# Two-layer decoder step with gated convolution, windowed attention and feed-forward blocks

A Trainium2 kernel in raw Bass, and a series of changes to it. Each change is traced through the code, then its result is given.

The kernel carries 1024 prompt tokens and 8 sample tokens, held in `X`, through a convolution layer and an attention layer, each followed by a feed-forward block, and then through a final norm. The sync engine loads weight tiles into two `RAW` slots, and gpsimd splits each into a high and a low part in `W`, so that a float32r matmul runs as the three `PASSES`. In attention the tensor engine makes scores, transposes and head sums for 32 `UNITS`, the scalar engine makes exponentials and high parts, the vector engine makes maxima, reciprocals and low parts, and gpsimd scales `PX`. Small buffers such as `SMALL`, `PX` and most PSUM banks are reused every second unit. All order between engines comes from semaphores, and most of the wait values are kept by `Count` objects.

## The inputs

The reference program's inputs, by name, type and shape:

~~~text
x_prompt: float32 [1, 1024, 1024]
x_sample: float32 [8, 1, 1024]
state_conv: float32 [1, 8, 30, 1024]
cache_k: float32 [1, 8, 128, 4, 64]
cache_v: float32 [1, 8, 128, 4, 64]
state_ffn: float32 [2, 8, 2, 2816]
norm_mix: float32 [2, 1024]
norm_ffn: float32 [2, 1024]
norm_final: float32 [1024]
conv_w_pw1: float32 [1, 1024, 2048]
conv_b_pw1: float32 [1, 2048]
conv_w_dw: float32 [1, 31, 1024]
conv_b_dw: float32 [1, 1024]
conv_ln_g: float32 [1, 1024]
conv_ln_b: float32 [1, 1024]
conv_w_pw2: float32 [1, 1024, 1024]
conv_b_pw2: float32 [1, 1024]
attn_w_qkv: float32 [1, 1024, 1536]
attn_sinks: float32 [1, 16]
attn_w_o: float32 [1, 1024, 1024]
ffn_w_in: float32 [2, 1024, 5632]
ffn_w_dw: float32 [2, 3, 2816]
ffn_b_dw: float32 [2, 2816]
ffn_w_down: float32 [2, 2816, 1024]
~~~

## The kernel

This version passes the check below. Parts that the changes do not touch are left out, as marked.

~~~python
from contextlib import ExitStack, contextmanager
import numpy as np
import concourse.bass as bass
from concourse import mybir
F32 = mybir.dt.float32
F32R = mybir.dt.float32r
ALU = mybir.AluOpType
ACT = mybir.ActivationFunctionType
AX = mybir.AxisListType.X
P = 128
D = 1024
KT = D // P
SEQ = 1024
NS = 8
T = SEQ + NS
NCH = 3
CH = T // NCH
BANK = 512
NB = SEQ // P
F = 2816
FT = F // P
CW = 31
HIST = CW - 1
NT = 10
NLATE = 3
NTA = 7
K_TILE = (6, 0)
HD = 64
GROUP = 4
NH = 16
NKV = 4
ROT = HD // 4
WIN = 128
EPS = 1e-6
SCALE = HD ** -0.5
MASKED = -1e30
PADK = P + T
WKC = HIST + T
WKP = -(-WKC // 8) * 8
R_MIX, R_FFN, R_FIN, R_B1, R_DW, R_BDW, R_LNG, R_LNB, R_B2 = 0, 2, 4, 5, 7, 38, 39, 40, 41
NPAR = 42
FR_W, FR_B, FR_ST, NFR = 0, 3, 4, 20
C_ID, C_ONE, C_PERM, C_SEL = 0, 128, 256, 384
NCONST = 392
# ... lines 45 to 69 left out
    def __init__(self):
        self.n, self.turn = 0, 0
    def up(self):
        self.n += 1
        return 1
    def next(self, by=1):
        self.n += by
        return self.at()
    def at(self, back=0):
        assert self.n - back > 0, "no wait is for less than one signal"
        return self.turn + (self.n - back)
    def due(self, back=0):
        return self.n - back > 0
# ... lines 83 to 93 left out
def build(nc, a):
    ctx = ExitStack()
    with ctx:
        def sb(name, shape, dt=F32, stack=ctx):
            return stack.enter_context(nc.sbuf_tensor(name, shape, dt))
        def sem(name):
            return ctx.enter_context(nc.semaphore(name))
        X = sb("X", [P, KT, T])
        W = sb("W", [P, 2, 2, D], F32R)
        RAW = sb("RAW", [P, 2, D])
        CST = sb("CST", [P, NCONST])
        PAR = sb("PAR", [P, KT, NPAR])
        FPAR = sb("FPAR", [P, FT, 2 * NFR])
        TOK = sb("TOK", [P, 4, NB + 1])
        CKEEP = sb("CKEEP", [P, KT, HIST + NS])
        NSINK = sb("NSINK", [P, NH])
        SINKC = sb("SINKC", [NH, 2])
        EPSC = sb("EPSC", [P, 1])
        SMALL = sb("SMALL", [P, 2, 7, GROUP])
        with ExitStack() as s:
            sb("skip_tiles_0_1", [P, 2, WKP], F32, s)
            GSPLIT = sb("GSPLIT", [P, 2, WKP], F32R, s)
            sb("skip_tile_4", [P, WKP], F32, s)
            DIAGB = sb("DIAGB", [P, 2, NT - NTA, P], F32R, s)
            sb("skip_tiles_6_8", [P, 4 * WKP - 2 * (NT - NTA) * P], F32, s)
            DIAGA = sb("DIAGA", [P, 2, NTA, P], F32R, s)
        WK = sb("WK", [P, 9, WKP])
        GKEEP = sb("GKEEP", [P, 2, FT, 2 + NS])
        PBLK = sb("PBLK", [P, NS, NS, NH])
        TAPLO = WK[:, 6, 256:256 + KT * NT].rearrange("p (m k) -> p m k", m=KT)
        TAPHI = GSPLIT[:, 0, 0:KT * NT].rearrange("p (m k) -> p m k", m=KT)
        sb("diagonals_end", [P, max(0, 2 * NTA * P - 2 * FT * (2 + NS) - NS * NS * NH)])
        with ExitStack() as s:
            XIN = sb("XIN", [P, NB, D], F32, s)
        with ExitStack() as s:
            CONV = sb("CONV", [P, KT, T], F32, s)
        with ExitStack() as s:
            MID = sb("MID", [P, 2, 2, T], F32R, s)
        with ExitStack() as s:
            YOUT = sb("YOUT", [P, NB, D], F32, s)
        QA = sb("QA", [P, 2, GROUP, T])
        with ExitStack() as s:
            H = sb("H", [P, 2, KT, T], F32R, s)
        KR = sb("KR", [P, 2, 2, PADK], F32R)
        VR = sb("VR", [P, 2, NB + 1, NKV * HD], F32R)
        MASK = sb("MASK", [P, 2, BANK], F32R)
        QS = sb("QS", [P, 2, 2, BANK], F32R)
        PX = sb("PX", [P, 2, GROUP, 2 * P])
        PT = sb("PT", [P, 2, 2, BANK], F32R)
        IDR = sb("IDR", [P, P], F32R)
        PS = ctx.enter_context(nc.psum_tensor("PS", [P, 8, BANK], F32))
        IDENT, ONES, PERM = (CST[:, c:c + P] for c in (C_ID, C_ONE, C_PERM))
        SEL = CST[:, C_SEL:C_SEL + NS]
        RS, ACC = WK[:, 0, 0:T], WK[:, 1, 0:T]
        SQ = [WK[:, 2, 0:T], WK[:, 3, 0:T]]
        COS, SIN = WK[:, 7, 0:T], WK[:, 8, 0:T]
        HISTORY = WK[:, 7:9, :].rearrange("p a n -> p (a n)")[:, 0:KT * NS * HIST]
        def chunks(ap):
            return ap.rearrange("p (c n) -> p c n", c=NCH)
        def par(m, r):
            if isinstance(m, int):
                return PAR[:, m, r:r + 1]
            return PAR[:, bass.ds(m, 1), r:r + 1].rearrange("p a b -> p (a b)")
        def fpar(f, r, n=1):
            if isinstance(f, int):
                return FPAR[:, f, r:r + n]
            return FPAR[:, bass.ds(f, 1), r:r + n].rearrange("p a b -> p (a b)")
        def tile(t, m, lo=0, hi=T):
            if isinstance(m, int):
                return t[:, m, lo:hi]
            return t[:, bass.ds(m, 1), lo:hi].rearrange("p a b -> p (a b)")
        def htile(part, m):
            if isinstance(m, int):
                return H[:, part, m, :]
            return H[:, part, bass.ds(m, 1), :].rearrange("p a b -> p (a b)")
# ... lines 169 to 207 left out
        s_conv = sem("conv_done")
        s_g = sem("gate_rows")
        s_t2 = sem("last_tap")
        s_gc = sem("gate_conv")
        s_silu = sem("silu_ready")
        s_m = sem("mid_ready")
        s_mh = sem("mid_hi")
        s_mid = sem("mid_split")
        s_heads = sem("heads_ready")
        s_kvh = sem("kv_hi")
        s_kv = sem("kv_ready")
        s_kvo = sem("kv_turned")
        s_kvr = sem("kv_rows_taken")
        s_qh = sem("q_hi")
        s_qs = sem("q_split")
        s_sc = sem("scores_done")
        s_nm = sem("negative_max")
        s_ex = sem("exp_done")
        s_pd = sem("inverse_sums_ready")
        s_pn = sem("probs_ready")
        s_pt = sem("probs_turned")
        s_pth = sem("probs_hi")
        s_ptl = sem("probs_split")
        s_pv = sem("heads_done")
        s_ov = sem("heads_taken")
        s_small = sem("small_values")
        s_svx = sem("sample_scores_shifted")
        s_sm = sem("sample_mm")
        s_sv = sem("sample_dve")
        s_sa = sem("sample_act")
        s_xg = sem("x_gained")
        s_st = sem("stores")
        up = "(k p) n -> p k n"
        w_pw1 = a["conv_w_pw1"][0].rearrange(up, p=P)
        w_pw2 = a["conv_w_pw2"][0].rearrange(up, p=P)
        w_qkv = a["attn_w_qkv"][0].rearrange(up, p=P)
        w_in = [a["ffn_w_in"][l].rearrange(up, p=P) for l in range(2)]
        w_dn = [a["ffn_w_down"][l].rearrange("(t p) n -> p t n", p=P) for l in range(2)]
        w_o = a["attn_w_o"][0].rearrange("(a h g d) n -> h d a g n", a=2, h=2, g=GROUP)
        acc_marks = []
        GROWS = [WK[:, 6:9, :].rearrange("p a n -> p (a n)"), WK[:, 0:3, :].rearrange("p a n -> p (a n)")]
        LNSQ = [WK[:, 2, 0:T], WK[:, 5, 0:T]]
        UNITS = [(n, p, hf) for n in range(NB) for p in range(2) for hf in range(2)]
        HEADS, KV_READY = 2 + 2 * KT, 5
        ROW_DMAS = 20
        STORES = 23
        block = ctx.enter_context(nc.Block())
        @block.sync
        def _(sp):
            ready = Count()
            n = [0]
            def load(src_halves, slot):
                if n[0] >= 2:
                    sp.wait_ge(s_w, ready.at(1))
                n[0] += 1
                for h, src in enumerate(src_halves):
                    dst = RAW[h * HD:(h + 1) * HD, slot, :]
                    dst = dst.rearrange("p (k n) -> p k n", k=src.shape[-2])
                    sp.dma_start(dst, src).then_inc(s_raw[slot], 16)
                ready.n += 1
            def halves(w, col):
                return [w[h * HD:(h + 1) * HD, :, bass.ds(col, P)] for h in range(2)]
            def down(l, i, half):
                return [w_dn[l][h * HD:(h + 1) * HD, bass.ds(i * 2, 2), half * BANK:(half + 1) * BANK]
                        for h in range(2)]
            def ffn(l):
                def gate(f, slot):
                    load(halves(w_in[l], f * P), slot)
                def upp(f, slot):
                    load(halves(w_in[l], f * P + F), slot)
# ... lines 278 to 299 left out
            vcol, kcol = (NH + NKV) * HD, NH * HD
            for j, col in enumerate([vcol, vcol + P, kcol, kcol + P]):
                load(halves(w_qkv, col), j % 2)
            with turns(sp, 0, KT // 2, {ready: 2}) as i:
                load(halves(w_qkv, i * 2 * P), 0)
                load(halves(w_qkv, i * 2 * P + P), 1)
            def wo(m, slot):
                sp.wait_ge(s_w, ready.at(1))
                for h in range(2):
                    for b in range(2):
                        dst = RAW[h * HD:(h + 1) * HD, slot, b * BANK:(b + 1) * BANK]
                        sp.dma_start(dst.rearrange("p (g n) -> p g n", g=GROUP),
                                     w_o[h, :, b, :, bass.ds(m * P, P)]).then_inc(s_raw[slot], 8 * 2)
                ready.n += 1
# ... lines 314 to 324 left out
            sp.wait_ge(s_st, 16 * STORES)
        @block.gpsimd
        def _(pool):
            started, ready, hi = Count(), Count(), Count()
            raw = [Count(), Count()]
            def split(slot, per, free):
                pool.wait_ge(s_raw[slot], raw[slot].next(per))
                if free:
                    pool.wait_ge(s_wstart, started.at())
                started.n += 1
                pool.sem_inc(s_go, 1)
                nc.gpsimd.tensor_copy(W[:, slot, 0, :], RAW[:, slot, :]).then_inc(s_hi, hi.up())
                pool.wait_ge(s_hi, hi.at())
                nc.gpsimd.tensor_tensor(W[:, slot, 1, :], RAW[:, slot, :],
                                                  W[:, slot, 0, :].bitcast(F32), ALU.subtract).then_inc(s_w, ready.up())
            def stretch(count, per=32):
                with turns(pool, 0, count // 2, {started: 2, ready: 2, hi: 2, raw[0]: per, raw[1]: per}):
                    split(0, per, True)
                    split(1, per, True)
            split(0, 32, False)
            split(1, 32, True)
            n_ffn = 3 * FT
            tt, cg = Count(), Count()
            def add_conv(i):
                pool.wait_ge(s_tt, tt.next())
                if tt.n > 1:
                    pool.wait_ge(s_cs, tt.at(1))
                nc.gpsimd.tensor_tensor(ACC, ACC, tile(CONV, i), ALU.add).then_inc(s_cs, 1)
            split(0, 32, True)
            split(1, 32, True)
            split(0, 32, True)
            split(1, 32, True)
            add_conv(0)
            with turns(pool, 3, KT, {started: 2, ready: 2, hi: 2, raw[0]: 32, raw[1]: 32, tt: 1}) as i:
                split(0, 32, True)
                split(1, 32, True)
                add_conv(i - 2)
            split(0, 32, True)
            add_conv(KT - 2)
            add_conv(KT - 1)
            split(1, 32, True)
            stretch(KT - 2 + n_ffn + 4 + KT)
            split(0, 64, True)
            for u, (n, p, hf) in enumerate(UNITS):
                pool.wait_ge(s_pd, u + 1)
                nc.gpsimd.tensor_tensor(PX[:, hf], PX[:, hf],
                                        SMALL[:, hf, 6, :].unsqueeze(2).broadcast_to((P, GROUP, 2 * P)),
                                        ALU.mult).then_inc(s_pn, 1)
            split(1, 64, True)
            stretch(KT - 2, 64)
            stretch(n_ffn)
        def attention_dve(dve):
            v = nc.vector
            own = Count()
            kvh, qh, qs = Count(), Count(), Count()
            sc, nm, ex, pn = Count(), Count(), Count(), Count()
            pth, ptl = Count(), Count()
            sv = Count()
            small = Count()
            v.memset(KR[:, :, :, 0:P].bitcast(F32), 0.0).then_inc(s_kv, own.up())
            v.memset(VR[:, :, 0, :].bitcast(F32), 0.0).then_inc(s_kv, own.up())
            for p in range(2):
                dve.wait_ge(s_kvh, kvh.next())
                v.tensor_tensor(KR[:, 1, p, P:PADK], WK[:, K_TILE[p], 0:T], KR[:, 0, p, P:PADK].bitcast(F32),
                                        ALU.subtract).then_inc(s_kv, own.up())
            dve.wait_ge(s_kvo, 1)
            v.tensor_copy(WK[0:NS, 8, 0:BANK], PS[0:NS, 4, :])
            v.tensor_copy(WK[:, 8, BANK:BANK + 256], PS[:, 5, 0:256])
            v.tensor_copy(WK[:, 8, BANK + 256:2 * BANK], PS[:, 3, 256:BANK]).then_inc(s_kvr, 1)
            dve.wait_ge(s_kvh, kvh.next(3))
            v.tensor_tensor(VR[:, 1, 1:NB + 1, :].rearrange("p (a b) n -> p a (b n)", b=2), PS[:, 0:4, :],
                                    VR[:, 0, 1:NB + 1, :].rearrange("p (a b) n -> p a (b n)", b=2).bitcast(F32),
                                    ALU.subtract).then_inc(s_kv, own.up())
            assert own.n == KV_READY
            def q_lo(n, p):
                dve.wait_ge(s_qh, qh.next())
                v.tensor_tensor(QS[:, p, 1, :].rearrange("p (g n) -> p g n", g=GROUP),
                                       QA[:, p, :, n * P:(n + 1) * P],
                                       QS[:, p, 0, :].rearrange("p (g n) -> p g n", g=GROUP).bitcast(F32), ALU.subtract).then_inc(s_qs, qs.up())
            def stats(n, p, hf):
                j = 2 * p + hf
                dve.wait_ge(s_sc, sc.next())
                v.tensor_reduce(SMALL[:, hf, 0, :],
                                            PS[:, 2 * hf:2 * hf + 2, :].rearrange("p a (g n) -> p (a g) n", g=2), AX, ALU.max).then_inc(s_small, small.up())
                dve.wait_ge(s_small, small.at())
                nsink = NSINK[:, j * GROUP:(j + 1) * GROUP]
                v.scalar_tensor_tensor(SMALL[:, hf, 1, :], SMALL[:, hf, 0, :], -SCALE, nsink, ALU.mult, ALU.min).then_inc(s_nm, nm.up())
                dve.wait_ge(s_nm, nm.at())
                v.tensor_tensor(SMALL[:, hf, 2, :], SMALL[:, hf, 1, :], nsink, ALU.subtract).then_inc(s_nm, nm.up())
            def norm(n, p, hf):
                dve.wait_ge(s_ex, ex.next())
                v.tensor_tensor(SMALL[:, hf, 5, :], SMALL[:, hf, 3, :], SMALL[:, hf, 4, :], ALU.add).then_inc(s_small, small.up())
                dve.wait_ge(s_small, small.at())
                v.reciprocal(SMALL[:, hf, 6, :], SMALL[:, hf, 5, :]).then_inc(s_pd, pn.up())
            def probs_lo():
                dve.wait_ge(s_pth, pth.next())
                v.tensor_tensor(PT[:, 1], PS[:, 4:6, :], PT[:, 0].bitcast(F32), ALU.subtract).then_inc(s_ptl, ptl.up())
            q_lo(0, 0)
            stats(*UNITS[0])
            q_lo(0, 1)
            stats(*UNITS[1])
            norm(*UNITS[0])
            for u in range(len(UNITS)):
                if u + 2 < len(UNITS):
                    stats(*UNITS[u + 2])
                if u + 1 < len(UNITS):
                    norm(*UNITS[u + 1])
                probs_lo()
                if u + 4 < len(UNITS) and UNITS[u + 4][2] == 0:
                    q_lo(*UNITS[u + 4][:2])
            smm, sa = Count(), Count()
            Z = WK[:, 6, :]
            qb = Z[:, 0:256].rearrange("p (a b h) -> p a b h", a=2, b=NS)
            dve.wait_ge(s_sm, smm.next())
            v.tensor_copy(WK[:, 4:6, 0:D], PS[:, 0:4, :].rearrange("p (a b) n -> p a (b n)", b=2)).then_inc(s_sv, sv.up())
            v.memset(Z[:, 0:256], 0.0).then_inc(s_small, small.up())
            dve.wait_ge(s_small, small.at())
            for p in range(2):
                for hf in range(2):
                    rows, h0 = slice(hf * HD, (hf + 1) * HD), (2 * p + hf) * GROUP
                    last = v.tensor_copy(qb[rows, p, :, h0:h0 + GROUP].rearrange("p b g -> p g b"), QA[rows, p, :, SEQ:T])
            last.then_inc(s_sv, sv.up())
            dve.wait_ge(s_sm, smm.next())
            ss, sn = WK[0:NH, 7, 0:D], WK[0:NH, 7, D:D + NS]
            sw = ss.rearrange("p (w b q) -> p w b q", w=8, b=NS)
            sbw = ss.rearrange("p (w b q) -> p b w q", w=8, b=NS)
            mx, neg, es, den = (Z[0:NH, c:c + NS] for c in (384, 392, 400, 408))
            def wide(x):
                return x.unsqueeze(1).unsqueeze(3).broadcast_to((NH, 8, NS, 16))
            for b in range(NS):
                v.tensor_copy(sw[:, :, b, :], PS[0:NH, 4 + b // 4, (b % 4) * P:(b % 4 + 1) * P].rearrange("p (w q) -> p w q", w=8))
# ... lines 456 to 475 left out
            dve.wait_ge(s_small, small.at())
            v.reciprocal(mx, den).then_inc(s_small, small.up())
            dve.wait_ge(s_small, small.at())
            v.tensor_tensor(sn, sn, mx, ALU.mult).then_inc(s_small, small.up())
# ... lines 480 to 487 left out
            for k in range(8):
                v.tensor_tensor(PBLK[:, k], pts[:, k, :].unsqueeze(1).broadcast_to((P, NS, NH)),
                                SEL.unsqueeze(2).broadcast_to((P, NS, NH)), ALU.mult)
            v.tensor_tensor(Z[0:NS, 256:256 + P].rearrange("p (b h) -> p b h", b=NS),
                                   Z[0:NS, 544:544 + NH].unsqueeze(1).broadcast_to((NS, NS, NH)),
                                   IDENT[0:NS, 0:NS].unsqueeze(2).broadcast_to((NS, NS, NH)), ALU.mult).then_inc(s_sv, sv.up())
            dve.wait_ge(s_sm, smm.next())
            for p in range(2):
                for hf in range(2):
                    rows, h0 = slice(hf * HD, (hf + 1) * HD), (2 * p + hf) * GROUP
                    src = PS[rows, 1, p * P:(p + 1) * P].rearrange("p (b h) -> p h b", b=NS)[:, h0:h0 + GROUP, :]
                    last = v.tensor_copy(QA[rows, p, :, SEQ:T], src)
            last.then_inc(s_sv, sv.up())
            dve.wait_ge(s_sv, sv.at())
        @block.vector
        def _(dve):
# ... lines 504 to 510 left out
            def side(s):
                return PS[:, 3 * s:3 * s + 3, 0:CH]
            def split_lo(m, x, gain=None):
                dve.wait_ge(s_hh, hh.next())
                if gain is None:
                    v.tensor_tensor(htile(1, m), x, htile(0, m).bitcast(F32), ALU.subtract).then_inc(s_h, h.up())
                else:
                    v.scalar_tensor_tensor(htile(1, m), x, gain, htile(0, m).bitcast(F32),
                                                 ALU.mult, ALU.subtract).then_inc(s_h, h.up())
            def split_x(row):
                with turns(dve, 0, KT, {hh: 1, h: 1}) as m:
                    split_lo(m, tile(X, m), par(m, row))
            def add_square(o):
                dve.wait_ge(s_sq, sq.next())
                dve.wait_ge(s_acc, acc.at())
                v.tensor_tensor(ACC, ACC, SQ[o], ALU.add).then_inc(s_acc, acc.up())
            def clear_acc():
                if sums.due():
                    dve.wait_ge(s_sum, sums.at())
                v.memset(ACC, 0.0).then_inc(s_acc, acc.up())
            def token_scale():
                dve.wait_ge(s_root, root.next())
                v.reciprocal(TOK[:, 2, :], TOK[:, 1, :]).then_inc(s_rec, rec.up())
            def norm_scale():
                sums.n += 1
                token_scale()
                dve.wait_ge(s_bc, bc.next())
                v.tensor_copy(RS[:, 0:SEQ].rearrange("p (c n) -> p c n", c=2), PS[:, 6:8, :]).then_inc(s_bcr, bcr.up())
                dve.wait_ge(s_bc, bc.next())
                v.tensor_copy(RS[:, SEQ:T], PS[:, 6, 0:NS]).then_inc(s_bcr, bcr.up())
                dve.wait_ge(s_bcr, bcr.at())
            def x_add(m, s, bias=None):
                dve.wait_ge(s_mm, mm.next())
                x = chunks(tile(X, m))
                if bias is None:
                    v.tensor_tensor(x, side(s), x, ALU.add).then_inc(s_pr, pr.up())
                else:
                    v.scalar_tensor_tensor(x, side(s), bias, x, ALU.add, ALU.add).then_inc(s_pr, pr.up())
# ... lines 549 to 570 left out
            GL, TA, TG, SIG, TM = (WK[:, k, :] for k in (4, 2, 3, 5, 6))
# ... lines 572 to 578 left out
            def scale_tile():
                dve.wait_ge(s_mm, mm.next())
                dve.wait_ge(s_v, own.at())
                v.tensor_tensor(chunks(TA[:, 0:T]), side(0), chunks(RS), ALU.mult).then_inc(s_pr, pr.up())
                dve.wait_ge(s_mm, mm.next())
                dve.wait_ge(s_sig, sig.at())
                v.tensor_tensor(chunks(TG[:, 0:T]), side(1), chunks(RS), ALU.mult).then_inc(s_pr, pr.up())
            def conv_taps(i, lo, hi):
                c = tile(CONV, i, 0, SEQ)
                for k in range(lo, hi):
                    v.scalar_tensor_tensor(c, GL[:, k:k + SEQ], par(i, R_DW + k), c, ALU.mult, ALU.add).then_inc(s_v, own.up())
                    dve.wait_ge(s_v, own.at())
            def finish_tile(i):
                conv_taps(i, CW - NT - NLATE, CW - NT)
                if isinstance(i, int):
                    c2 = CONV[:, i, 0:SEQ].rearrange("p (c n) -> p c n", c=2)
                else:
                    c2 = CONV[:, bass.ds(i, 1), 0:SEQ].rearrange("p a (c n) -> p (a c) n", c=2)
                v.tensor_tensor(c2, PS[:, 6:8, :], c2, ALU.add).then_inc(s_tt, tt.up())
            def conv_tile(i):
# ... lines 599 to 604 left out
                v.tensor_tensor(TM[:, 0:240].rearrange("p (b k) -> p b k", b=NS),
                                     hist.rearrange("p (b k) -> p b k", b=NS),
                                     taps.unsqueeze(1).broadcast_to((P, NS, HIST)), ALU.mult).then_inc(s_v, own.up())
                dve.wait_ge(s_v, own.at())
                v.tensor_reduce(TM[:, 240:248], TM[:, 0:240].rearrange("p (b k) -> p b k", b=NS), AX, ALU.add).then_inc(s_v, own.up())
# ... lines 610 to 619 left out
            def par_taps(i):
                if isinstance(i, int):
                    return PAR[:, i, R_DW:R_DW + HIST]
                return PAR[:, bass.ds(i, 1), R_DW:R_DW + HIST].rearrange("p a b -> p (a b)")
# ... lines 624 to 633 left out
            MU = TG[:, 0:T]
# ... lines 635 to 642 left out
            dve.wait_ge(s_root, root.next())
            v.reciprocal(RS, RS).then_inc(s_v, own.up())
            dve.wait_ge(s_v, own.at())
            y = Count()
# ... lines 647 to 662 left out
            GB, TT, MM = WK[:, 4, :], WK[:, 5, 0:T], WK[:, 6, 0:T]
# ... lines 664 to 729 left out
            def raw_heads(s, t):
                dve.wait_ge(s_mm, mm.next())
                if heads.due():
                    dve.wait_ge(s_heads, heads.at())
                v.tensor_copy(chunks(WK[:, 1 + t % 2, 0:T]), side(s)).then_inc(s_pr, pr.up())
            def turn_heads(s, t):
                R = WK[:, 1 + t % 2, 0:T]
# ... lines 737 to 794 left out
        def _(act):
# ... lines 796 to 810 left out
            for l in range(2):
                b = l * NFR
                fr += [(frow[b + FR_W:b + FR_B, 0:F], a["ffn_w_dw"][l]),
                       (frow[b + FR_B:b + FR_ST, 0:F], a["ffn_b_dw"][l:l + 1]),
                       (frow[b + FR_ST:b + NFR, 0:F], a["state_ffn"][l].rearrange("b k f -> (b k) f"))]
            assert len(rows) + len(fr) == ROW_DMAS
            for dst, src in rows + fr:
                act.dma_start(dst, src).then_inc(s_rows, 16)
# ... lines 819 to 828 left out
            F_ = sc_.activation
            def square(src, dst, reader_back=1):
                act.wait_ge(s_acc, acc.at(reader_back))
                acc.n += 1
                F_(dst, src, ACT.Square).then_inc(s_sq, sq.up())
            def roots():
                act.wait_ge(s_sum, sums.next())
                F_(TOK[:, 1, 0:NB], PS[:, 6, 0:NB], ACT.Sqrt, scale=1.0 / D, bias=EPSC[:, :])
                F_(TOK[0:NS, 1, NB:NB + 1], PS[0:NS, 6, NB:NB + 1], ACT.Sqrt, scale=1.0 / D,
                   bias=EPSC[0:NS, :]).then_inc(s_root, root.up())
            def split_x(row):
                with turns(act, 0, KT, {hh: 1}) as m:
                    F_(htile(0, m), tile(X, m), ACT.Identity, scale=par(m, row)).then_inc(s_hh, hh.up())
            def residual_squares():
                acc.n += 1
                with turns(act, 0, KT // 2, {pr: 2, acc: 2, sq: 2}) as i:
                    for o in range(2):
                        act.wait_ge(s_pr, pr.next())
                        square(tile(X, i * 2 + o), SQ[o])
# ... lines 848 to 856 left out
            def diagonals(i, D_, first):
                for k in range(D_.shape[2]):
                    F_(D_[:, 0, k, :], IDENT, ACT.Identity, scale=par(i, R_DW + CW - NT + first + k))
                    lo = TAPLO[:, bass.ds(i, 1), first + k:first + k + 1].rearrange("p a b -> p (a b)")
                    last = F_(D_[:, 1, k, :], IDENT, ACT.Identity, scale=lo)
                last.then_inc(s_diag, diag.up())
            GL, TG, SIG = (WK[:, k, :] for k in (4, 3, 5))
# ... lines 864 to 868 left out
            def conv_act(i):
                act.wait_ge(s_pr, pr.next(2))
                F_(SIG[:, 0:T], TG[:, 0:T], ACT.Sigmoid, bias=par(i, R_B1 + 1)).then_inc(s_sig, sig.up())
                act.wait_ge(s_glu, glu.next())
                F_(GSPLIT[:, 0, 0:WKC], GL[:, 0:WKC], ACT.Copy).then_inc(s_gh, gh.up())
                F_(tile(CKEEP, i, 0, HIST + NS), GL[:, SEQ:WKC], ACT.Copy)
                F_(tile(CONV, i, 0, SEQ), GL[:, 0:SEQ], ACT.Identity, scale=par(i, R_DW), bias=par(i, R_BDW)).then_inc(s_tap0, tap0.up())
                diagonals(i, DIAGB, NTA)
# ... lines 877 to 905 left out
            GB, TT, MM = WK[:, 4, :], WK[:, 5, 0:T], WK[:, 6, 0:T]
# ... lines 907 to 910 left out
                def gate(f):
                    act.wait_ge(s_pr, pr.next())
                    F_(tile(GKEEP[:, l], f, 0, 2 + NS), GB[:, SEQ:2 + T], ACT.Copy)
                    F_(TT, GB[:, 2:2 + T], ACT.Identity, scale=fpar(f, base + FR_W + 2), bias=fpar(f, base + FR_B)).then_inc(s_t2, t2.up())
                    act.wait_ge(s_gc, gc.next())
                    F_(TT, TT, ACT.Silu).then_inc(s_silu, silu.up())
                def value(q):
                    pr.n += 1
                    act.wait_ge(s_m, m_.next())
                    F_(MID[:, q, 0, :], MM, ACT.Copy).then_inc(s_mh, mh.up())
# ... lines 921 to 942 left out
            act.wait_ge(s_kvr, 1)
            F_(VR[:, 0, 1:NB + 1, :].rearrange("p (a b) n -> p a (b n)", b=2), PS[:, 0:4, :], ACT.Copy).then_inc(s_kvh, kvh.up())
            act.wait_ge(s_kv, KV_READY)
            kn, vn = a["new_k_prompt"], a["new_v_prompt"]
# ... lines 947 to 953 left out
            qh, sc, nm, ex = Count(), Count(), Count(), Count()
            pt, pth, pv, ov = Count(), Count(), Count(), Count()
            def q_hi(n, p):
                if n > 0:
                    act.wait_ge(s_sc, 4 * (n - 1) + 2 * p + 2)
                F_(QS[:, p, 0, :].rearrange("p (g n) -> p g n", g=GROUP), QA[:, p, :, n * P:(n + 1) * P], ACT.Copy).then_inc(s_qh, qh.up())
            def exps(n, p, hf):
                j = 2 * p + hf
                act.wait_ge(s_nm, nm.next(2))
                for g in range(GROUP):
                    F_(PX[:, hf, g, :], PS[:, 2 * hf + g // 2, (g % 2) * 256:(g % 2 + 1) * 256], ACT.Exp,
                       scale=SCALE, bias=SMALL[:, hf, 1, g:g + 1], accum_out=SMALL[:, hf, 3, g:g + 1])
                F_(SMALL[:, hf, 4, :], SMALL[:, hf, 2, :], ACT.Exp).then_inc(s_ex, ex.up())
            q_hi(0, 0)
            exps(*UNITS[0])
            q_hi(0, 1)
            exps(*UNITS[1])
            for u, (n, p, hf) in enumerate(UNITS):
                act.wait_ge(s_pt, pt.next())
                F_(PT[:, 0], PS[:, 4:6, :], ACT.Copy).then_inc(s_pth, pth.up())
                if u + 4 < len(UNITS) and UNITS[u + 4][2] == 0:
                    q_hi(*UNITS[u + 4][:2])
                if u + 2 < len(UNITS):
                    exps(*UNITS[u + 2])
                act.wait_ge(s_pv, pv.next())
                rows_ = slice(hf * HD, (hf + 1) * HD)
                F_(QA[rows_, p, :, n * P:(n + 1) * P],
                          PS[rows_, 6 + hf, :].rearrange("p (g n) -> p g n", g=GROUP), ACT.Copy).then_inc(s_ov, ov.up())
            sa = Count()
            act.wait_ge(s_svx, 1)
# ... lines 984 to 990 left out
            pr.n += 12 + KT + 2
            residual_squares()
            ffn(1)
            xg = Count()
            act.wait_ge(s_acc, acc.at())
            for m in range(KT):
                F_(X[:, m, :], X[:, m, :], ACT.Identity, scale=par(m, R_FIN)).then_inc(s_xg, xg.up())
            roots()
            trr.n = 2 + KT
            act.wait_ge(s_trr, trr.next(5))
            act.dma_start(a["new_conv_prompt"][0, 0], WK[0:HIST, 5, 0:D]).then_inc(s_st, 16)
            act.dma_start(a["new_conv_sample"][0, :, HIST - 1, :], WK[HIST:HIST + NS, 5, 0:D]).then_inc(s_st, 16)
            for l in range(2):
                act.dma_start(a["new_ffn_prompt"][l, 0], GROWS[l][0:2, 0:F]).then_inc(s_st, 16)
                act.dma_start(a["new_ffn_sample"][l, :, 1, :], GROWS[l][2:2 + NS, 0:F]).then_inc(s_st, 16)
        def attention_pe(pe, transpose, PASSES):
            matmul = nc.tensor.matmul
            kv, qs, sc, ex = Count(), Count(), Count(), Count()
            pn, pt, ptl, pth = Count(), Count(), Count(), Count()
            pv, ov = Count(), Count()
            smm, sdv = Count(), Count()
            pe.wait_ge(s_heads, HEADS)
            for j in range(2):
                for b in range(NB):
                    transpose(PS[:, b // 2, (b % 2) * 256 + j * P:(b % 2) * 256 + (j + 1) * P],
                              WK[:, 4 + j, b * P:(b + 1) * P])
                transpose(PS[0:NS, 4, j * P:(j + 1) * P], WK[:, 4 + j, SEQ:T])
                kt = WK[:, K_TILE[j], :]
                transpose(PS[:, 5, j * P:(j + 1) * P], kt[:, SEQ - P:SEQ])
                last = transpose(PS[0:NS, 4, (2 + j) * P:(3 + j) * P], kt[:, SEQ:T])
            last.then_inc(s_kvo, 1)
            pe.wait_ge(s_kv, kv.next(KV_READY))
            def scores(n, p, hf):
                if hf == 0:
                    pe.wait_ge(s_qs, qs.next())
                if ex.due(1):
                    pe.wait_ge(s_ex, ex.at(1))
# ... lines 1028 to 1030 left out
                for b in range(2):
                    for g in (2 * b, 2 * b + 1):
                        for q, (kp, qp) in enumerate(PASSES):
                            out = PS[:, 2 * hf + b, (g % 2) * 256:(g % 2 + 1) * 256]
                            matmul(out, QS[rows, p, qp, g * P:(g + 1) * P],
                                   KR[rows, kp, p, n * P:n * P + 2 * P],
                                   start=(g % 2 == 0 and q == 0), stop=False, skip_group_check=True)
                    last = matmul(PS[:, 2 * hf + b, :], IDR[:, :], MASK[:, first, :], start=False, stop=True,
                                  skip_group_check=True)
                last.then_inc(s_sc, sc.up())
            def turn(n, p, hf):
                pe.wait_ge(s_pn, pn.next())
                if ptl.due():
                    pe.wait_ge(s_ptl, ptl.at())
                ptl.n += 1
                for s in range(2):
                    for g in range(GROUP):
                        last = transpose(PS[:, 4 + s, g * P:(g + 1) * P], PX[:, hf, g, s * P:(s + 1) * P])
                last.then_inc(s_pt, pt.up())
            def heads(n, p, hf):
                if ov.due(1):
                    pe.wait_ge(s_ov, ov.at(1))
                ov.n += 1
                pth.n += 1
                pe.wait_ge(s_pth, pth.at())
                for q, (vp, pp) in enumerate(((0, 0), (1, 0), (0, 1))):
                    if pp == 1:
                        pe.wait_ge(s_ptl, ptl.at())
                    for s in range(2):
                        vb = VR[:, :, n + s, p * P:(p + 1) * P]
                        last = matmul(PS[:, 6 + hf, :], vb[:, vp, :], PT[:, pp, s, :],
                                      start=(s == 0 and q == 0), stop=(s == 1 and q == 2))
                last.then_inc(s_pv, pv.up())
            for u in range(3):
                scores(*UNITS[u])
            for u in range(len(UNITS)):
                turn(*UNITS[u])
                if u + 3 < len(UNITS):
                    scores(*UNITS[u + 3])
                heads(*UNITS[u])
            pe.wait_ge(s_ov, ov.at())
            pe.wait_ge(s_cache, 32)
            for p in range(2):
                for k in range(NS):
                    last = transpose(PS[:, 2 * p + k // 4, (k % 4) * P:(k % 4 + 1) * P],
                                     WK[:, 0:2, 0:D][:, k // 4, (k % 4) * 256 + p * P:(k % 4) * 256 + (p + 1) * P])
            last.then_inc(s_sm, smm.up())
            pe.wait_ge(s_sv, sdv.next(2))
# ... lines 1079 to 1096 left out
            for p in range(2):
                for k in range(8):
                    matmul(PS[:, 1, p * P:(p + 1) * P], WK[:, 2 + k // 4, (k % 4) * 256 + p * P:(k % 4) * 256 + (p + 1) * P],
                           PBLK[:, k, :, :].rearrange("p b h -> p (b h)"), start=(k == 0), stop=False)
                last = matmul(PS[:, 1, p * P:(p + 1) * P], WK[0:NS, 8, p * P:(p + 1) * P], pnb, start=False, stop=True)
            last.then_inc(s_sm, smm.up())
            pe.wait_ge(s_sv, sdv.next())
        @block.tensor
        def _(pe):
# ... lines 1106 to 1113 left out
            PASSES = ((0, 0), (0, 1), (1, 0))
            def begin_group():
                if pr.due(1):
                    pe.wait_ge(s_pr, pr.at(1))
                pr.n += 1
            def dense(side, slot, wait_h=False, hooks={}):
                pe.wait_ge(s_w, w.next())
                begin_group()
                for k in range(KT):
                    if wait_h:
                        pe.wait_ge(s_h, h.next())
                    for q, (wp, hp) in enumerate(PASSES):
                        for c in range(NCH):
                            last = matmul(PS[:, 3 * side + c, 0:CH], W[:, slot, wp, k * P:(k + 1) * P],
# ... lines 1128 to 1134 left out
            def down(slot):
                pe.wait_ge(s_w, w.next())
                for m in range(4):
                    begin_group()
                    side = (m + 1) % 2
                    for t in range(2):
                        for q, (wp, hp) in enumerate(PASSES):
                            for c in range(NCH):
                                last = matmul(PS[:, 3 * side + c, 0:CH],
# ... lines 1144 to 1149 left out
            def token_sums():
                acc.n = next(ACCS)
                pe.wait_ge(s_acc, acc.at())
                for b in range(NB + 1):
                    n = P if b < NB else NS
                    last = matmul(PS[0:n, 6, b:b + 1], ACC[:, b * P:b * P + n], ONES[:, 0:1], start=True, stop=True)
                last.then_inc(s_sum, sums.up())
            def broadcast():
                pe.wait_ge(s_rec, rec.next())
                for b in range(NB):
                    last = matmul(PS[:, 6 + b // 4, (b % 4) * P:(b % 4 + 1) * P],
                                  TOK[:, 2, b:b + 1].broadcast_to((P, P)), IDENT, start=True, stop=True)
                last.then_inc(s_bc, bc.up())
            def broadcast_samples():
                pe.wait_ge(s_bcr, bcr.next())
                matmul(PS[:, 6, 0:NS], TOK[0:NS, 2, NB:NB + 1].broadcast_to((NS, P)), IDENT[0:NS, 0:NS],
                       start=True, stop=True).then_inc(s_bc, bc.up())
                bcr.n += 1
            def transpose(out, in_):
                n = in_.shape[0]
                return nc.tensor.transpose(out, in_, IDENT[0:n, 0:n])
# ... lines 1171 to 1181 left out
            for m in range(KT):
                last = transpose(PS[:, 7, m * NS:(m + 1) * NS], WK[0:NS, 3, m * P:(m + 1) * P])
            last = matmul(PS[:, 7, 64:64 + NH], ONES[0:1, :], WK[0:1, 3, D:D + NH], start=True, stop=True)
            last.then_inc(s_tr, tr.up())
            pe.wait_ge(s_trr, trr.next(2))
# ... lines 1187 to 1195 left out
            ACCS = iter(acc_marks)
            dense(0, 0, wait_h=True, hooks={1: token_sums})
            dense(1, 1, hooks={1: broadcast, 4: broadcast_samples})
            gs, diag, td, tt = (Count() for _ in range(4))
            def last_taps():
# ... lines 1201 to 1205 left out
                for k in range(NT):
                    if k == NTA:
                        pe.wait_ge(s_diag, diag.next())
                    diagonal = DIAGA[:, :, k, :] if k < NTA else DIAGB[:, :, k - NTA, :]
                    for q, (wp, gp) in enumerate(PASSES):
                        for c in range(2):
                            col = CW - NT + k + c * BANK
# ... lines 1213 to 1224 left out
            for c in range(NCH):
                last = matmul(PS[:, c, 0:CH], ONES, ACC[:, c * CH:(c + 1) * CH], start=True, stop=True)
            last.then_inc(s_sum, sums.up())
            sq, sqd = Count(), Count()
            sq.n = KT
            for m in range(KT):
# ... lines 1231 to 1234 left out
                last.then_inc(s_sqd, sqd.up())
            dense(0, 0, wait_h=True)
            dense(1, 1)
            with turns(pe, 1, KT // 2, {w: 2, started: 2, mm: 2, pr: 2}):
                dense(0, 0)
                dense(1, 1)
            def ffn():
                dense(0, 0, wait_h=True, hooks={1: token_sums})
                dense(1, 1, hooks={1: broadcast, 4: broadcast_samples})
                dense(0, 0)
# ... lines 1245 to 1257 left out
            def swap(side, t):
                begin_group()
                raw_group = t + 2 if t < 2 else 2 * t + 1
                pe.wait_ge(s_pr, before + raw_group + 1)
                for c in range(NCH):
                    last = matmul(PS[:, 3 * side + c, 0:CH], PERM, WK[:, 1 + t % 2, c * CH:(c + 1) * CH],
                                  start=True, stop=True)
                last.then_inc(s_mm, mm.up())
            before = pr.n
            dense(0, 0, wait_h=True, hooks={1: token_sums})
            dense(1, 1, hooks={1: broadcast, 4: broadcast_samples})
            dense(0, 0)
# ... lines 1270 to 1275 left out
            attention_pe(pe, transpose, PASSES)
            dense(0, 0, wait_h=True)
            dense(1, 1)
            with turns(pe, 1, KT // 2, {w: 2, started: 2, mm: 2, pr: 2}):
# ... lines 1280 to 1310 left out
_INS = ["x_prompt", "x_sample", "state_conv", "cache_k", "cache_v", "state_ffn", "norm_mix", "norm_ffn", "norm_final",
        "conv_w_pw1", "conv_b_pw1", "conv_w_dw", "conv_b_dw", "conv_ln_g", "conv_ln_b", "conv_w_pw2", "conv_b_pw2",
        "attn_w_qkv", "attn_sinks", "attn_w_o", "ffn_w_in", "ffn_w_dw", "ffn_b_dw", "ffn_w_down"]
_OUTS = [("y_prompt", (1, SEQ, D)), ("y_sample", (NS, 1, D)),
# ... lines 1315 to 1318 left out
def kernel(**inputs):
# ... lines 1320 to 1325 left out
    for name, x in arrays.items():
        aps[name] = nc.dram_tensor(f"in_{name}", x.shape, F32, kind="ExternalInput").ap()
    for name, shape in _OUTS:
        aps[name] = nc.dram_tensor(f"out_{name}", shape, F32, kind="ExternalOutput").ap()
# ... lines 1330 to 1333 left out
~~~

## The check

Each version is built for the chip and then run in the instruction-level simulator with its race detector on. The run must end, and the outputs must be finite and agree with the reference within bounds. A version can fail by a data race (a PSUM bank conflict among them), a semaphore race, a deadlock, NaN or inf, wrong values, a read of memory that it has not written, or a refusal by the build. The simulator fills memory that was never written with NaN and refuses most reads of bytes that still belong to an earlier tile.

## Change 1, to the kernel above

~~~diff
--- before.py
+++ after.py
@@ -223,7 +223,6 @@
         s_sc = sem("scores_done")
         s_nm = sem("negative_max")
         s_ex = sem("exp_done")
-        s_pd = sem("inverse_sums_ready")
         s_pn = sem("probs_ready")
         s_pt = sem("probs_turned")
         s_pth = sem("probs_hi")
@@ -364,14 +363,7 @@
             add_conv(KT - 1)
             split(1, 32, True)
             stretch(KT - 2 + n_ffn + 4 + KT)
-            split(0, 64, True)
-            for u, (n, p, hf) in enumerate(UNITS):
-                pool.wait_ge(s_pd, u + 1)
-                nc.gpsimd.tensor_tensor(PX[:, hf], PX[:, hf],
-                                        SMALL[:, hf, 6, :].unsqueeze(2).broadcast_to((P, GROUP, 2 * P)),
-                                        ALU.mult).then_inc(s_pn, 1)
-            split(1, 64, True)
-            stretch(KT - 2, 64)
+            stretch(KT, 64)
             stretch(n_ffn)
         def attention_dve(dve):
             v = nc.vector
@@ -415,7 +407,10 @@
                 dve.wait_ge(s_ex, ex.next())
                 v.tensor_tensor(SMALL[:, hf, 5, :], SMALL[:, hf, 3, :], SMALL[:, hf, 4, :], ALU.add).then_inc(s_small, small.up())
                 dve.wait_ge(s_small, small.at())
-                v.reciprocal(SMALL[:, hf, 6, :], SMALL[:, hf, 5, :]).then_inc(s_pd, pn.up())
+                v.reciprocal(SMALL[:, hf, 6, :], SMALL[:, hf, 5, :]).then_inc(s_small, small.up())
+                dve.wait_ge(s_small, small.at())
+                v.tensor_tensor(PX[:, hf], PX[:, hf],
+                                       SMALL[:, hf, 6, :].unsqueeze(2).broadcast_to((P, GROUP, 2 * P)), ALU.mult).then_inc(s_pn, pn.up())
             def probs_lo():
                 dve.wait_ge(s_pth, pth.next())
                 v.tensor_tensor(PT[:, 1], PS[:, 4:6, :], PT[:, 0].bitcast(F32), ALU.subtract).then_inc(s_ptl, ptl.up())
@@ -1006,7 +1001,7 @@
         def attention_pe(pe, transpose, PASSES):
             matmul = nc.tensor.matmul
             kv, qs, sc, ex = Count(), Count(), Count(), Count()
-            pn, pt, ptl, pth = Count(), Count(), Count(), Count()
+            pn, pt, ptl = Count(), Count(), Count()
             pv, ov = Count(), Count()
             smm, sdv = Count(), Count()
             pe.wait_ge(s_heads, HEADS)
@@ -1051,13 +1046,10 @@
                 if ov.due(1):
                     pe.wait_ge(s_ov, ov.at(1))
                 ov.n += 1
-                pth.n += 1
-                pe.wait_ge(s_pth, pth.at())
-                for q, (vp, pp) in enumerate(((0, 0), (1, 0), (0, 1))):
-                    if pp == 1:
-                        pe.wait_ge(s_ptl, ptl.at())
-                    for s in range(2):
-                        vb = VR[:, :, n + s, p * P:(p + 1) * P]
+                pe.wait_ge(s_ptl, ptl.at())
+                for s in range(2):
+                    vb = VR[:, :, n + s, p * P:(p + 1) * P]
+                    for q, (vp, pp) in enumerate(PASSES):
                         last = matmul(PS[:, 6 + hf, :], vb[:, vp, :], PT[:, pp, s, :],
                                       start=(s == 0 and q == 0), stop=(s == 1 and q == 2))
                 last.then_inc(s_pv, pv.up())
~~~

The change moves the scaling of `PX` from gpsimd into `norm` on the vector engine, drops `s_pd`, merges the gpsimd splits, and makes `heads` wait once on `s_ptl` with the block loop outermost. Two things are to be checked: whether the `s_pn` increment in `norm` follows finished scaling once per unit, and whether the single `s_ptl` wait covers both `PT` halves that `heads` reads.

`norm` writes the reciprocal to row 6 with an `s_small` increment, waits for it, and then multiplies `PX[:, hf]`. Its leading `s_ex` wait is for the last of the five activations in `exps`; the Trainium skill's PSUM page calls that engine's queue strict FIFO. The multiply itself carries `.then_inc(s_pn, pn.up())`. One call before the loop and 31 inside it give 32 increments for the 32 waits in `turn`. `exps` of unit u+2 refills that `PX` slot only after `s_pt` reaches u+1, which `turn` signals behind its own `s_pn` wait. `norm` of u+2 then waits for `s_ex` at u+3, so row 6 is free as well. The merged `stretch(KT, 64)` makes 8 splits, matching 1 + 1 + 6.

`probs_lo` waits for `s_pth`, set by the copy into `PT[:, 0]`, before it writes `PT[:, 1]` and signals `s_ptl`. `turn` has already raised `ptl.n` to u+1, so the wait in `heads` covers both halves. The scalar engine rewrites `PT[:, 0]` only after `s_pv` reaches u+1, and `probs_lo` rewrites `PT[:, 1]` behind that copy. `PASSES` holds the same three products.

Verdict: it passes the check.

Result: the version passed the check.

## Change 2, on top of change 1

~~~diff
--- before.py
+++ after.py
@@ -407,10 +407,10 @@
                 dve.wait_ge(s_ex, ex.next())
                 v.tensor_tensor(SMALL[:, hf, 5, :], SMALL[:, hf, 3, :], SMALL[:, hf, 4, :], ALU.add).then_inc(s_small, small.up())
                 dve.wait_ge(s_small, small.at())
-                v.reciprocal(SMALL[:, hf, 6, :], SMALL[:, hf, 5, :]).then_inc(s_small, small.up())
+                v.reciprocal(SMALL[:, hf, 0, :], SMALL[:, hf, 5, :]).then_inc(s_small, small.up())
                 dve.wait_ge(s_small, small.at())
                 v.tensor_tensor(PX[:, hf], PX[:, hf],
-                                       SMALL[:, hf, 6, :].unsqueeze(2).broadcast_to((P, GROUP, 2 * P)), ALU.mult).then_inc(s_pn, pn.up())
+                                       SMALL[:, hf, 0, :].unsqueeze(2).broadcast_to((P, GROUP, 2 * P)), ALU.mult).then_inc(s_pn, pn.up())
             def probs_lo():
                 dve.wait_ge(s_pth, pth.next())
                 v.tensor_tensor(PT[:, 1], PS[:, 4:6, :], PT[:, 0].bitcast(F32), ALU.subtract).then_inc(s_ptl, ptl.up())
@@ -420,10 +420,10 @@
             stats(*UNITS[1])
             norm(*UNITS[0])
             for u in range(len(UNITS)):
+                if u + 1 < len(UNITS):
+                    norm(*UNITS[u + 1])
                 if u + 2 < len(UNITS):
                     stats(*UNITS[u + 2])
-                if u + 1 < len(UNITS):
-                    norm(*UNITS[u + 1])
                 probs_lo()
                 if u + 4 < len(UNITS) and UNITS[u + 4][2] == 0:
                     q_lo(*UNITS[u + 4][:2])
~~~

The change puts the reciprocal in row 0 of `SMALL` instead of row 6 and calls `norm` of the next unit before `stats` of the one after. Two things are to be checked: whether `SMALL[:, hf, 0, :]` keeps each value from its write to its last read, and whether the `s_ex` wait in `norm` can be met without the `stats` call that now follows it.

Row 0 of one `hf` is written by the `tensor_reduce` in `stats` of unit u and read by the `scalar_tensor_tensor` behind it, whose `s_nm` increment is awaited before `stats` ends. `norm` of u then writes its reciprocal there, waits on `s_small`, and the `PX` multiply reads it. The next writer is `stats` of u+2. With the new order `norm` of u+1 always stands between, even for u = 0. Its add and its reciprocal follow the multiply in a queue that the Trainium skill's PSUM page calls strict FIFO, and both are awaited on `s_small`. They use the other `hf`. So the multiply has finished before row 0 is overwritten.

`norm` of u+1 waits for `s_ex` at u+2, set by `exps` of u+1. That call needs `s_nm` at 2(u+2), and `stats` of u+1 ran one trip earlier, or before the loop when u = 0. On the scalar engine `exps` of u+1 stands behind the `s_pt` wait for u, met through `norm` of u-1. None of this needs `stats` of u+2.

Verdict: it passes the check.

Result: the version passed the check.

## Change 3, on top of change 2

~~~diff
--- before.py
+++ after.py
@@ -109,7 +109,7 @@
         NSINK = sb("NSINK", [P, NH])
         SINKC = sb("SINKC", [NH, 2])
         EPSC = sb("EPSC", [P, 1])
-        SMALL = sb("SMALL", [P, 2, 7, GROUP])
+        SMALL = sb("SMALL", [P, 2, 6, GROUP])
         with ExitStack() as s:
             sb("skip_tiles_0_1", [P, 2, WKP], F32, s)
             GSPLIT = sb("GSPLIT", [P, 2, WKP], F32R, s)
@@ -359,9 +359,9 @@
                 split(1, 32, True)
                 add_conv(i - 2)
             split(0, 32, True)
+            split(1, 32, True)
             add_conv(KT - 2)
             add_conv(KT - 1)
-            split(1, 32, True)
             stretch(KT - 2 + n_ffn + 4 + KT)
             stretch(KT, 64)
             stretch(n_ffn)
~~~

The change shrinks `SMALL` from seven rows to six and moves gpsimd's `split(1, 32, True)` ahead of the last two `add_conv` calls. Two things are to be checked: whether every access to `SMALL` stays within rows 0 to 5, and whether the `s_wstart` count awaited by the moved `split` can be reached before those two `add_conv` calls signal `s_cs`.

`stats` uses rows 0, 1 and 2 of `SMALL`. `exps` reads rows 1 and 2 and writes rows 3 and 4. `norm` reads 3 and 4, writes 5, and puts its reciprocal in row 0. All six rows lie within the new extent, so the first place holds.

Gpsimd makes 2 + 4 splits, then 5 trips of 2, which is 16; `split(0, 32, True)` is the 17th and the moved `split(1, 32, True)` the 18th. With `started.n` at 17, it waits for `s_wstart` at 17. The tensor engine's `turns` dictionary advances `started` by 2 for two `dense` calls, so count 17 is the start of the first `dense(0, 0, wait_h=True)` behind the 16 convolution calls. That call follows the matmuls of `ONES` with `ACC`, which sum all eight tiles and so need `s_cs` at 8.

`add_conv(0)` and the 5 trips have given 6. Numbers 7 and 8 come from `add_conv(KT - 2)` and `add_conv(KT - 1)`, now behind the waiting split. Gpsimd waits for the tensor engine, and the tensor engine waits for gpsimd: a deadlock.

Verdict: it deadlocks.

Result: the version deadlocked.

~~~text
DeadlockException: Deadlock detected!
simulate(): machine quiescent with 43 timeline(s) still parked — deadlock:
  core 0 I-1130: parked on SemWait { wait: SyncWait { sync_type: semaphore, id: 119, ant_name: Some("sums_done"), wait_mode: sem_ge_imm, wait_value: Some(2), wait_reg: None }, receive_overhead_ns: 7 }
  core 0 I-1133: parked on DeviceAcquire { device: Engine { engine: DVE, component: WAIT_STAGE }, role: OTHER, parts: DeviceParts { mask: 65535, mode: 0 } }
  core 0 I-3027: parked on SemWait { wait: SyncWait { sync_type: semaphore, id: 140, ant_name: Some("conv_done"), wait_mode: sem_ge_imm, wait_value: Some(1), wait_reg: None }, receive_overhead_ns: 8 }
  core 0 I-3029: parked on DeviceAcquire { device: Engine { engine: Activation, component: WAIT_STAGE }, role: OTHER, parts: DeviceParts { mask: 65535, mode: 0 } }
[cut]
~~~
